# A change to a kernel

A Trainium2 kernel in Tile. Each change is traced through the code before it is run; then its result is given, and at the end why.

## The inputs

From the reference program:

~~~python
D_MODEL = 1024
BATCH = 1
SEQ = 1024
DEPTH = 1
HEAD_DIM = 64
N_MIXERS = 4
GROUP_W = D_MODEL // N_MIXERS
GROUP_HEADS = GROUP_W // HEAD_DIM
CONV_K = 31
GLA_DK = HEAD_DIM // 2
GLA_RANK = 16
GLA_TAU = 16.0
GLA_CHUNK = 64
DIL_PAIRS = ((128, 1), (512, 4), (2048, 16))
DIL_BLOCK = 128
ROPE_THETA = 10000.0
SGU_CHUNK = 128
D_FF = 2816
FFN_CONV_K = 3
EPS = 1e-6
NEG_INF = -1e30
IN_WIDTHS = (
    GROUP_W, GROUP_W,
    GROUP_HEADS * GLA_DK, GROUP_HEADS * GLA_DK,
    GROUP_W, GROUP_W, GLA_RANK,
    GROUP_W, GROUP_W, GROUP_W,
    GROUP_W, GROUP_W,
)
N_IN = sum(IN_WIDTHS)
kernel_name = 'hybrid_four_mixer_block'
_first_inputs = setup_inputs
_narrow_inputs = setup_inputs
~~~

The reference program's inputs, by name, type and shape:

~~~text
x: float32 [1, 1024, 1024]
c: float32 [1, 1024]
ada_w: float32 [1, 1024, 6144]
ada_b: float32 [1, 6144]
ln1_g: float32 [1, 1024]
w_in: float32 [1, 1024, 2576]
conv_w: float32 [1, 31, 256]
conv_b: float32 [1, 256]
cln_g: float32 [1, 256]
cln_b: float32 [1, 256]
gla_w2: float32 [1, 16, 128]
gla_b: float32 [1, 128]
gla_norm_g: float32 [1, 64]
sgu_ln_g: float32 [1, 256]
sgu_ln_b: float32 [1, 256]
sgu_w: float32 [1, 4, 128, 128]
sgu_b: float32 [1, 4, 128]
w_out: float32 [1, 1024, 1024]
ln2_g: float32 [1, 1024]
ffn_up: float32 [1, 1024, 5632]
ffn_conv_w: float32 [1, 3, 5632]
ffn_conv_b: float32 [1, 5632]
ffn_down: float32 [1, 2816, 1024]
lnf_g: float32 [1024]
~~~

## The kernel

This version passes the check below. Parts that the changes do not touch are left out, as marked.

~~~python
from contextlib import ExitStack, contextmanager, nullcontext
import concourse.bass as bass
from concourse import mybir
from concourse._compat import with_exitstack
from concourse.masks import make_identity
F32 = mybir.dt.float32
F32R = mybir.dt.float32r
I32 = mybir.dt.int32
AF = mybir.ActivationFunctionType
ALU = mybir.AluOpType
AX = mybir.AxisListType
P = 128
D = 1024
S = 1024
KT = D // P
NT = S // P
DFF = 2816
FT = DFF // P
CONV_K = 31
EPS = 1e-6
N_M = 15
N_K2 = 5
ADA_1 = ((0,), (1,), (2, 3), (4, 5), (6, 7))
C_AV, C_AG = 0, 256
C_BQ, C_BK, C_BV, C_BG = 512, 640, 768, 1024
C_CQ, C_CK, C_CV = 1296, 1552, 1808
C_DU, C_DV = 2064, 2320
FEAT_COLS = (C_AG + P, C_CQ, C_CK, C_CQ + P, C_CK + P, C_BQ, C_BK)
TOK_COLS = (C_DV, C_DU, C_CV, C_BV)
O_C, O_L1, O_L2, O_CG, O_CB, O_VB, O_GB, O_SB, O_AB = 0, 8, 16, 24, 26, 28, 30, 31, 35
O_CW = 83
O_FW = O_CW + 62
O_FB = O_FW + 132
N_COL = O_FB + 44
@with_exitstack
def trunk(ctx, tc, x, cols, ada_1, ada_2, ada_b, w_a, w_feat, w_tok, w_glr, gla_w2, gla_norm_g,
          sgu_ln_g, sgu_ln_b, sgu_wt, w_out, ffn_up, ffn_down, lnf_g,
          rope_cos, rope_sin, dil_mask, gla_mask, head_mask, out):
    nc = tc.nc
    ve, ac, gp, pe, sy = nc.vector, nc.scalar, nc.gpsimd, nc.tensor, nc.sync
    cst = ctx.enter_context(tc.tile_pool(name="cst", bufs=1))
    big = ctx.enter_context(tc.tile_pool(name="big", bufs=1))
    def t_h(dt=F32R):
        return big.tile([P, 512], dt, tag="h", name="h_t", bufs=32)
    def t_x(dt=F32):
        return big.tile([P, 1024], dt, tag="x1", name="x1_t", bufs=8)
    def t_wf():
        return big.tile([P, 1088], F32, tag="wf", name="wf_t", bufs=2)
    def t_wh():
        return big.tile([P, 1088], F32R, tag="wh", name="wh_t", bufs=4)
    def split(dst_h, dst_l, src, eng):
        ac.copy(dst_h, src)
        eng.tensor_tensor(dst_l, src, dst_h.bitcast(F32), op=ALU.subtract)
    def rsqrt(dst, ss, shape, scale, pool):
        v = pool.tile(shape, F32, tag="rs_v", name="rs_v", bufs=2)
        t = pool.tile(shape, F32, tag="rs_t", name="rs_t", bufs=2)
        ve.tensor_scalar(v, ss, scale, EPS, op0=ALU.mult, op1=ALU.add)
        ve.tensor_scalar(dst.bitcast(I32), v.bitcast(I32), -0.5, 1597463007.0, op0=ALU.mult, op1=ALU.add)
        for _ in range(3):
            ve.tensor_tensor(t, dst, dst, op=ALU.mult)
            ve.scalar_tensor_tensor(t, t, -0.5, v, op0=ALU.mult, op1=ALU.mult)
            ve.scalar_tensor_tensor(dst, t, 1.5, dst, op0=ALU.add, op1=ALU.mult)
    def load_split(src, n, eng=None):
        f = t_wf()
        sy.dma_start(f[:, :n], src)
        h, l = t_wh(), t_wh()
        split(h[:, :n], l[:, :n], f[:, :n], eng or gp)
        return h, l
    def mm3(ps, lh, ll, rh, rl, first, last):
        pe.matmul(ps, ll, rh, start=first, stop=False)
        pe.matmul(ps, lh, rl, start=False, stop=False)
        return pe.matmul(ps, lh, rh, start=False, stop=last)
    def half(g):
        return slice(g * 512, (g + 1) * 512)
    ms = cst.tile([P, NT], F32, name="ms")
    rr = cst.tile([P, NT], F32, name="rr")
    adab1 = cst.tile([P, 2, KT], F32, name="adab1")
    ident = cst.tile([P, P], F32, name="ident")
    make_identity(nc, ident)
    ones = cst.tile([P, P], F32, name="ones")
    gp.memset(ones, 1.0)
    col = cst.tile([P, 384], F32, name="col")
    sy.dma_start(col[:, :N_COL], cols)
    def cc(o, n=1):
        return col[:, o:o + n]
    cond = cst.tile([P, KT], F32, name="cond")
    dec = cst.tile([P, 16], F32, name="dec")
    mod = cst.tile([P, 5, KT], F32, name="mod")
    active = []
    def spawn(g):
        active.append(g)
    def step():
        for g in list(active):
            if next(g, 0) == 0:
                active.remove(g)
    def weave(main, *bgs):
        credit = [0.0] * len(bgs)
        for _ in main:
            for n, (g, rate) in enumerate(bgs):
                credit[n] += rate
                while credit[n] >= 1:
                    credit[n] -= 1
                    next(g, 0)
            step()
    def flush(*gens):
        for g in gens:
            for _ in g:
                step()
        while active:
            step()
    class Weights:
        def __init__(self, srcs):
            self.srcs, self.nd, self.f, self.ready, self.debt = srcs, 0, [], [], 0
        def dma(self):
            if self.nd < len(self.srcs):
                src, n = self.srcs[self.nd]
                f = t_wf()
                sy.dma_start(f[:, :n], src)
                self.f.append((f, n))
                self.nd += 1
        def split(self):
            if not self.f:
                self.dma()
            if self.f:
                f, n = self.f.pop(0)
                h, l = t_wh(), t_wh()
                split(h[:, :n], l[:, :n], f[:, :n], gp)
                self.ready.append((h, l))
                self.dma()
        def get(self):
            if not self.ready:
                self.split()
                self.debt += 1
            return self.ready.pop(0)
        def refill(self):
            yield 1
            if self.debt:
                self.debt -= 1
            else:
                self.split()
    ph1 = ExitStack()
    c1 = ph1.enter_context(tc.tile_pool(name="c1", bufs=1))
    sm1 = ph1.enter_context(tc.tile_pool(name="sm1", bufs=2))
    m1 = ph1.enter_context(tc.tile_pool(name="m1", bufs=1))
    ps1 = ph1.enter_context(tc.tile_pool(name="ps1", bufs=1, space=bass.MemoryType.PSUM))
    def t_m(dt=F32):
        return m1.tile([P, 1024], dt, tag="m", name="m_t", bufs=N_M)
    def p_s():
        return ps1.tile([P, 512], F32, tag="s", name="s_ps", bufs=8)
    def x_load(i):
        sy.dma_start(xt[i], x[i * P:(i + 1) * P, :])
    g1b = c1.tile([P, 1024], F32, name="g1b")
    xt = [t_x() for _ in range(NT)]
    ada_t = {}
    SQ = ((1, 2), (1, 3))
    PM = (4, 0, 0, 0, 0)
    def ada_load(p):
        ada_t[p] = []
        ts = ADA_1[p]
        for q in range(2 * len(ts)):
            f = (t_x() if ts[0] > 3 and q % 2 else t_m())
            sy.dma_start(f, ada_1[2 * ts[0] + q])
            ada_t[p].append(f.rearrange("p (k n) -> p k n", k=4 // len(ts)))
    def ada_block(p, k):
        nk = 4 // len(ADA_1[p])
        return ada_t[p][k // nk][:, k % nk, :]
    def ada_mac(p):
        acc = accs[p] = sm1.tile([P, 512], F32, tag="k2", name="acc1", bufs=N_K2)[:, :256 * len(ADA_1[p])]
        for k in range(PM[p], KT):
            if k == PM[p]:
                r = ve.tensor_scalar(acc, ada_block(p, k), cond[:, k:k + 1], None, op0=ALU.mult)
            else:
                r = ve.scalar_tensor_tensor(acc, ada_block(p, k), cond[:, k:k + 1], acc, op0=ALU.mult, op1=ALU.add)
        mac_last[:] = [r.ins]
    W1 = Weights([(w_a[k], 1024) for k in range(4)] + [(w_feat[FEAT_COLS.index(C_AG + P)], 1024)]
                 + [(w_feat[1], 1024), (w_feat[2], 1024), (w_tok[2, 0], 1024), (w_tok[2, 1], 1024), (w_feat[3], 1024), (w_feat[4], 1024)]
                 + [(w_glr[0], 1088), (w_glr[1], 1088), (w_tok[3, 0], 1024), (w_tok[3, 1], 1024), (w_feat[5], 1024), (w_feat[6], 1024)]
                 + [(w_tok[0, 0], 1024), (w_tok[0, 1], 1024), (w_tok[1, 0], 1024), (w_tok[1, 1], 1024)])
    for i in range(4):
        x_load(i)
    ada_load(0)
    W1.dma()
    ada_load(1)
    for i in range(4, 8):
        x_load(i)
    ada_load(2)
    ac.activation(cond, cc(O_C, 8), AF.Silu)
    ve.tensor_scalar(adab1[:, 0, :], cc(O_AB + 8, 8), 1.0, None, op0=ALU.add)
    ve.tensor_scalar(adab1[:, 1, :], cc(O_AB + 32, 8), 1.0, None, op0=ALU.add)
    def row_scale(tiles, g, outs, pool, on_ac=()):
        rsqrt(rr[:, 4 * g:4 * g + 4], ms[:, 4 * g:4 * g + 4], [P, 4], 1.0 / D, pool)
        for i in range(4):
            r = rr[:, 4 * g + i:4 * g + i + 1]
            if i in on_ac:
                ac.mul(outs[i], tiles[4 * g + i], r)
            else:
                scaled = ve.tensor_scalar(outs[i], tiles[4 * g + i], r, None, op0=ALU.mult)
        return scaled.ins
    @contextmanager
    def after(*ins):
        with ExitStack() as st:
            for i in ins:
                st.enter_context(tc.issue_after(i))
            yield
    def norm_T(rows, k, ps_tile):
        tp = ps_tile()
        for j in range(4):
            pe.transpose(tp[:, j * P:(j + 1) * P], rows[j][:, k * P:(k + 1) * P], ident)
        return tp
    xrT = [t_m() for _ in range(KT)]
    def norm1(g, behind=None):
        xr = xt[4 * g:4 * g + 4]
        for i in range(4):
            m = ms[:, 4 * g + i:4 * g + i + 1]
            if (g, i) in SQ:
                parts = sm1.tile([P, 2], F32, tag="sq2", name="sq2")
                junk = sm1.tile([P, 512], F32, tag="k2", name="junk", bufs=N_K2)
# ... lines 218 to 221 left out
            else:
                with tc.issue_after(behind) if behind else nullcontext():
                    ac.activation(g1b, xr[i], AF.Square, accum_out=m)
        return row_scale(xt, g, xr, sm1, (1, 3))
    def norm1_T(g, ks):
        for k in ks:
            tp = norm_T(xt[4 * g:4 * g + 4], k, p_s)
            (ve.tensor_copy if k in (3, 7) else ac.copy)(xrT[k][:, half(g)], tp)
    hH = [[None, None] for _ in range(KT)]
# ... lines 231 to 233 left out
    def ada_sum(p):
        for n in range(2 * len(ADA_1[p])):
            c = 2 * ADA_1[p][0] + n
            cs = slice(n * P, (n + 1) * P)
            ms_ = [(ada_block(p, k)[:, cs], cond[:, k:k + 1]) for k in range(PM[p])]
            if p in accs:
                ms_.append((accs[p][:, cs], ones[:, 0:1]))
            for i, (w, v) in enumerate(ms_):
                r = pe.matmul(sum_ps[:, c:c + 1], w, v, start=i == 0, stop=i == len(ms_) - 1)
        return r.ins
    def ada_mod(p):
        t0, n = ADA_1[p][0], len(ADA_1[p])
        tp, ks = sum_ps[:, 2 * t0:2 * (t0 + n)], slice(t0, t0 + n)
        ve.tensor_tensor(mod[:, 1, ks], tp[:, 0:n], cc(O_AB + t0, n), op=ALU.add)
        ve.tensor_tensor(mod[:, 0, ks], tp[:, n:2 * n], adab1[:, 0, ks], op=ALU.add)
        ve.tensor_tensor(mod[:, 0, ks], mod[:, 0, ks], cc(O_L1 + t0, n), op=ALU.mult)
    def modulate(ks, g):
        for k in ks:
            hf = xrT[k][:, half(g)]
            hH[k][g], hL[k][g] = t_h(), t_h()
            r = ac.activation(hH[k][g], hf, AF.Identity, bias=mod[:, 1, k:k + 1], scale=mod[:, 0, k:k + 1])
            if g:
                ve.tensor_scalar(hf, hf, mod[:, 0, k:k + 1], mod[:, 1, k:k + 1], op0=ALU.mult, op1=ALU.add)
            else:
                r = ac.activation(hf, hf, AF.Identity, bias=mod[:, 1, k:k + 1], scale=mod[:, 0, k:k + 1])
            gp.tensor_tensor(hL[k][g], hf, hH[k][g].bitcast(F32), op=ALU.subtract)
        return r
    def first(wk, ks, g):
        for k in ks:
            for n in range(3):
                for ft in range(4 - g):
                    cs = slice((k % 2) * 512 + ft * P, (k % 2) * 512 + (ft + 1) * P)
                    r = pe.matmul(a_ps[ft][g], wk[n == 1][:, cs], hL[k][g] if n == 2 else hH[k][g],
                                  start=k == 0 and n == 0, stop=k == KT - 1 and n == 2)
        return r.ins
    sum_ps = p_s()
    ve.memset(sum_ps, 0.0)
    scaled = norm1(0)
    norm1_T(0, range(2))
    with after(scaled):
        ada_mac(0)
        W1.split()
        with after(*mac_last):
            ada_mac(1)
    ada_sum(0)
    wk = W1.get()
    ada_mod(0)
    r0 = modulate(ADA_1[0], 0).ins
    a_ps = [[p_s(), None] for _ in range(4)]
    with after(ada_sum(1)):
# ... lines 284 to 289 left out
    for p in range(1, len(ADA_1)):
# ... lines 291 to 304 left out
        rounded = modulate(ks, 1)
        with tc.issue_after(rounded.ins):
            W1.split()
        if p + 1 < len(ADA_1):
            with after(*mac_last) if p > 1 else after(scaled):
                ada_mac(p + 1)
            ada_sum(p + 1)
        first(wk, ks, 1)
    W1.split()
    def proj_feat(done, halves=(0, 1)):
        wh, wl = W1.get()
# ... lines 316 to 369 left out
    def chain(*gens):
        for g in gens:
            yield from g
# ... lines 373 to 378 left out
    def gate(t, g, val, gt):
        ac.activation(hA[t][:, half(g)], gt, AF.Sigmoid)
        yield 1
        ve.tensor_tensor(hA[t][:, half(g)], val, hA[t][:, half(g)], op=ALU.mult)
# ... lines 383 to 397 left out
    def conv_norm():
        for g in range(2):
            mv = sm1.tile([P, 4, 2], F32, tag="mvD", name="mvA", bufs=2)
            rs = sm1.tile([P, 4], F32, tag="rsD", name="rsA", bufs=2)
            tk = t_m()
            for i in range(0, 4, 2):
# ... lines 404 to 410 left out
                for n in range(2):
                    st = sm1.tile([P, 6], F32, tag="bn", name="bn", bufs=2)
# ... lines 413 to 416 left out
            for i in range(4):
                tv = tk[:, i * 256:(i + 1) * 256]
                ve.tensor_scalar(tv, tv, mv[:, i, 0:1], rs[:, i:i + 1], op0=ALU.subtract, op1=ALU.mult)
            yield 1
            for t in range(2):
# ... lines 422 to 424 left out
                yield 1
                ac.activation(yA[t][:, half(g)], tp, AF.Identity, bias=cc(O_CB + t), scale=cc(O_CG + t))
    def silus():
        for t in range(2):
            ac.activation(yA[t], yA[t], AF.Silu)
            oT[t] = yA[t]
            have.update(((t, 0), (t, 1)))
        for i in range(2):
            ac.activation(sg[i], sg[i], AF.Silu)
            v3 = sg[i].rearrange("p (a e) -> p a e", e=64)
            gp.tensor_tensor(v3, v3, ngb.unsqueeze(1).broadcast_to([P, 16, 64]), op=ALU.mult)
            yield 1
        have.add("sg")
# ... lines 438 to 446 left out
    gp.affine_select(out=wT, in_=wT, pattern=[[0, 4], [1, P]], compare_op=ALU.is_ge, fill=0.0, base=0, channel_multiplier=-1)
    vD, uD = [], []
    def d_v(b, ps):
# ... lines 450 to 458 left out
        mv = sm1.tile([P, 4, 2], F32, tag="mvD", name="mvD", bufs=2)
        rs = sm1.tile([P, 4], F32, tag="rsD", name="rsD", bufs=2)
        for i in range(4):
            st = sm1.tile([P, 6], F32, tag="bn", name="bn", bufs=2)
# ... lines 463 to 465 left out
        for i in range(4):
            vv = v[:, i * 256:(i + 1) * 256]
            ve.tensor_scalar(vv, vv, mv[:, i, 0:1], rs[:, i:i + 1], op0=ALU.subtract, op1=ALU.mult)
        yield 1
        v3 = v.rearrange("p (i n) -> p i n", i=4)
        gp.tensor_tensor(v3, v3, lgb[:, 0:1, :].broadcast_to([P, 4, 256]), op=ALU.mult)
        gp.tensor_tensor(v3, v3, lgb[:, 1:2, :].broadcast_to([P, 4, 256]), op=ALU.add)
    def d_u(b, ps):
# ... lines 474 to 495 left out
        for n in range(2):
# ... lines 497 to 499 left out
            yield 1
            oH[6 + n][q], oL[6 + n][q] = t_h(), t_h()
            split(oH[6 + n][q], oL[6 + n][q], tp, ve)
    cosT, sinT = t_m(), t_m()
    sy.dma_start(cosT, rope_cos)
# ... lines 505 to 507 left out
    def rope(key):
        st = {}
        def done(g, ps):
            if g == 0:
                st["x"], st["y"] = t_m(), t_x()
            X, Y = st["x"], st["y"]
# ... lines 514 to 524 left out
            if key[1] == "0":
                qk[key] = t_m(F32R), t_x(F32R)
                split(*qk[key], Y, gp)
            else:
                qk[key] = Y
        return done
    def c_v(b, ps):
        if b == 0:
            vC.extend([t_m(), t_m()])
        yield 1
        ac.copy(vC[b // 2][:, half(b % 2)], ps)
    conv = conv_taps()
    def gate1(g, ps):
        return gate(1, g, a_ps[1][g], ps)
# ... lines 539 to 545 left out
    def attend(hp, qb):
# ... lines 547 to 552 left out
        mx = sm1.tile([P, 2, 3], F32, tag="mx", name="mx", bufs=4)
        den = mx[:, :, 2]
        scs, ss = [None, None], [None, None]
        def score(hl):
            r = slice(64 * hl, 64 * hl + 64)
            scs[hl] = []
            for c0, c1_ in chunks:
                sc = p_s()
                if hp == 0:
                    mm3(sc[:, :c1_ - c0], q_[0][r, qs], q_[1][r, qs], k_[0][r, c0:c1_], k_[1][r, c0:c1_], True, True)
                else:
                    pe.matmul(sc[:, :c1_ - c0], q_[r, qs], k_[r, c0:c1_], start=True, stop=True)
                scs[hl].append(sc)
        def masked(hl):
            s = ss[hl] = t_m()
            for m, (c0, c1_) in enumerate(chunks):
                mo = 896 - qb * P
                ve.tensor_tensor_reduce(s[:, c0:c1_], scs[hl][m][:, :c1_ - c0], maskT[:, mo + c0:mo + c1_], 1.0, -3e38,
                                        ALU.add, ALU.max, mx[:, hl, m:m + 1])
            if len(chunks) == 2:
                ve.tensor_tensor(mx[:, hl, 0:1], mx[:, hl, 0:1], mx[:, hl, 1:2], op=ALU.max)
            ve.tensor_scalar(mx[:, hl, 0:1], mx[:, hl, 0:1], -0.125, None, op0=ALU.mult)
        def expo(hl):
            s = ss[hl]
            ac.activation(s[:, :n], s[:, :n], AF.Exp, bias=mx[:, hl, 0:1], scale=0.125, accum_out=den[:, hl:hl + 1])
        def normed(hl):
            ve.reciprocal(den[:, hl:hl + 1], den[:, hl:hl + 1])
            if hl == 0:
                gp.tensor_tensor(ss[hl][:, :n], ss[hl][:, :n], den[:, hl:hl + 1].broadcast_to([P, n]), op=ALU.mult)
            else:
                ac.mul(ss[hl][:, :n], ss[hl][:, :n], den[:, hl:hl + 1])
# ... lines 584 to 596 left out
        for b0 in range(0, qb + 1, 4):
            nb = min(4, qb + 1 - b0)
            pts = []
            for hl in range(2):
# ... lines 601 to 603 left out
                pt = sm1.tile([P, 512], F32, tag="k2", name="pt", bufs=N_K2)
# ... lines 605 to 620 left out
    def attention(order):
        for hp, qb in order:
            spawn(attend(hp, qb))
            yield 1
    ngb = c1.tile([P, 64], F32, name="ngb")
    sy.dma_start(ngb, gla_norm_g.rearrange("a b -> (a b)").partition_broadcast(P))
    w2 = c1.tile([16, P], F32, name="w2")
    sy.dma_start(w2, gla_w2)
    gm = c1.tile([P, P], F32, name="gm")
    sy.dma_start(gm, gla_mask)
    bd = c1.tile([P, 256], F32, name="bd")
# ... lines 632 to 649 left out
    def glr_done(i, ps):
        yield 1
        ac.copy(sg[i // 4][:, (i % 4) * 256:(i % 4 + 1) * 256], ps[:, 0:256])
        lrs = sm1.tile([P, 16], F32, tag="lrs", name="lrs", bufs=2)
        ve.tensor_copy(lrs, ps[:, 256:272])
        yield 1
        tp = p_s()
        pe.transpose(tp[0:16, 0:P], lrs, ident)
        yield 1
        ve.tensor_copy(gt["lr"][0:16, i * P:(i + 1) * P], tp[0:16, 0:P])
        if i == NT - 1:
            spawn(gates())
    def gates():
        gY, gE, rst = t_m(), t_m(), gt["lr"]
        for g in range(2):
# ... lines 665 to 667 left out
            ve.tensor_scalar(gY[:, half(g)], tp, cc(O_GB), None, op0=ALU.add)
            ac.activation(gE[:, half(g)], tp, AF.Abs, bias=cc(O_GB))
        gp.memset(rst, 1.0)
        gp.memset(rst[:, 0:1024:64], 0.0)
        ac.activation(gE, gE, AF.Exp, scale=-1.0)
        ac.activation(gE, gE, AF.Ln, bias=1.0)
        yield 1
        ve.scalar_tensor_tensor(gY, gY, 0.0, gE, op0=ALU.min, op1=ALU.subtract)
        bc = gE
        ve.tensor_tensor_scan(bc, rst, gY, 0.0, ALU.mult, ALU.add)
        b3 = bc.rearrange("p (c t) -> p c t", t=64)
        ee = rst
        ve.tensor_tensor(ee.rearrange("p (c t) -> p c t", t=64), b3[:, :, 63:64].broadcast_to([P, 16, 64]), b3, op=ALU.subtract)
        yield 1
        eq, ek = gY, t_m()
        ac.activation(eq, bc, AF.Exp, scale=1.0 / 16)
        ac.activation(ee, ee, AF.Exp, scale=1.0 / 16)
        ac.activation(ek, bc, AF.Exp, scale=-1.0 / 16)
        ac.activation(dec, bc[:, 63:1024:64], AF.Exp, scale=1.0 / 16)
        gt.update(eq=eq, ek=ek, ee=ee)
    def b_q(g, ps):
        yield 1
        e = gt["eq"][:, half(g)]
        ve.scalar_tensor_tensor(e, ps, 32 ** -0.5, e, op0=ALU.mult, op1=ALU.mult)
    def b_k(g, ps):
        yield 1
        for n in ("ek", "ee"):
            e = gt[n][:, half(g)]
            ve.tensor_tensor(e, ps, e, op=ALU.mult)
    def b_v(b, ps):
        if b == 0:
            vB.extend([t_x(), t_x()])
        yield 1
        ac.copy(vB[b // 2][:, half(b % 2)], ps)
    ada_flat = ada_b.rearrange("a b -> (a b)")
    def ada_rest(sec, bc=None):
        for blk in range(4):
            c0 = sec * 1024 + blk * 256
            acc = sm1.tile([P, 256], F32, tag="k1", name="acc2", bufs=4)
            for q in range(4):
                f = sm1.tile([P, 2, 256], F32, tag="k2", name="ad2", bufs=N_K2)
# ... lines 709 to 716 left out
            if bc is not None:
                adb = sm1.tile([P, 256], F32, tag="k1", name="adb", bufs=4)
# ... lines 719 to 725 left out
            else:
# ... lines 727 to 729 left out
                for j in range(2):
                    k = blk * 2 + j
                    if sec != 4:
                        ve.tensor_tensor(mod[:, sec if sec == 3 else 4, k:k + 1], tp[:, j:j + 1], cc(O_AB + sec * 8 + k), op=ALU.add)
                    else:
                        ve.scalar_tensor_tensor(mod[:, 2, k:k + 1], tp[:, j:j + 1], adab1[:, 1, k:k + 1],
                                                cc(O_L2 + k), op0=ALU.add, op1=ALU.mult)
    def modulations():
        yield from ada_rest(2, g1b)
        have.add("g1")
        yield from chain(ada_rest(3), ada_rest(4), ada_rest(5))
# ... lines 741 to 745 left out
    def split_o(kt, g):
        oH[kt][g], oL[kt][g] = t_h(), t_h()
        src = oT[kt][0][:, half(oT[kt][1])] if kt in (2, 3) else oT[kt][:, half(g)]
        split(oH[kt][g], oL[kt][g], src, gp if kt % 2 else ve)
    attz, kvz = [], []
    kez = c1.tile([P, 2, 2, P], F32, name="kez")
    gmb = gm.bitcast(I32).unsqueeze(1).broadcast_to([P, 4, P])
    bdm = bd.bitcast(I32).unsqueeze(1).broadcast_to([P, 2, 256])
    def gla_tiles():
        attz.extend([t_m(), t_m()])
        kvz.append(t_m().rearrange("p (a n) -> p a n", a=2))
        for z in (attz[0], attz[1], kvz[0], kez):
            gp.memset(z, 0.0)
    state = [None]
    def gla_att(q):
        for h in range(4):
            hs = slice(32 * h, 32 * h + 32)
            pa_ = p_s()
            for j in range(4):
                ts = slice((4 * q + j) * P, (4 * q + j + 1) * P)
                pe.matmul(pa_[:, j * P:(j + 1) * P], gt["ek"][hs, ts], gt["eq"][hs, ts], start=True, stop=True)
            at = attz[h // 2][:, half(h % 2)]
            ve.copy_predicated(at.rearrange("p (j n) -> p j n", j=4), gmb, pa_.rearrange("p (j n) -> p j n", j=4))
            if h % 2:
                yield 1
    def gla_tile(q, j, ob):
        T = 4 * q + j
        tp = p_s()
# ... lines 774 to 785 left out
        for c in range(2):
            sts.append(state[0])
            st = sm1.tile([P, 256], F32, tag="k1", name="st", bufs=4)
# ... lines 789 to 807 left out
    def gla(q):
# ... lines 809 to 817 left out
        gp.tensor_tensor(ob, ob, sg[q], op=ALU.mult)
        ss = sm1.tile([P, 16], F32, tag="ssB", name="ssB", bufs=2)
        ve.tensor_reduce(ss, sq.rearrange("p (a e) -> p a e", e=64), axis=AX.X, op=ALU.add)
        rB = sm1.tile([P, 16], F32, tag="rB", name="rB", bufs=2)
        rsqrt(rB, ss, [P, 16], 1.0 / 64, sm1)
        o3 = ob.rearrange("p (a e) -> p a e", e=64)
        ve.tensor_tensor(o3, o3, rB.unsqueeze(2).broadcast_to([P, 16, 64]), op=ALU.mult)
# ... lines 825 to 828 left out
        for n in range(2):
# ... lines 830 to 837 left out
            else:
                oH[2 + n][q], oL[2 + n][q] = t_h(), t_h()
                split(oH[2 + n][q], oL[2 + n][q], tp, ve)
    def splits(pairs):
        for kt, g in pairs:
            while (kt, g) not in have:
                yield 1
            split_o(kt, g)
            yield 1
    def delay(n, g):
        for _ in range(n):
            yield 1
        yield from g
    def linear():
        gla_tiles()
        yield from chain(gla(0), gla(1))
# ... lines 854 to 859 left out
    while "g1" not in have:
        next(ada)
        step()
    x1 = [None] * NT
    KORD = ((0, 1), (4, 5), (6, 7), (2, 3))
    WO = [(q, a) for _ in range(2) for q in range(2) for a in range(4)]
    def out_weights(q, a):
        wo.append(load_split(w_out[q, a], 1024))
    wo = []
    def out_more():
        yield 1
        if WO:
            out_weights(*WO.pop(0))
    def out_proj(g):
        x_again(g)
        for q in range(2):
            pos = [p_s() for _ in range(4)]
            for a in range(4):
                wh, wl = wo.pop(0)
                for i in range(4):
                    ts = slice(i * P, (i + 1) * P)
                    for n, kt in enumerate(KORD[a]):
                        mm3(pos[i], oH[kt][g][:, ts], oL[kt][g][:, ts], wh[:, half(n)], wl[:, half(n)],
                            a == 0 and n == 0, a == 3 and n == 1)
# ... lines 884 to 888 left out
    def out_done(ii, cs, po):
        yield 1
        t = sm1.tile([P, 512], F32, tag="k2", name="mix", bufs=N_K2)
        ve.tensor_tensor(t, po, g1b[:, cs], op=ALU.mult)
        gp.tensor_tensor(x1[ii][:, cs], x1[ii][:, cs], t, op=ALU.add)
    def x_again(g):
        for i in range(4 * g, 4 * g + 4):
            x1[i] = t_x()
            sy.dma_start(x1[i], x[i * P:(i + 1) * P, :])
    h2H = [[None, None] for _ in range(KT)]
    h2L = [[None, None] for _ in range(KT)]
    dr = ctx.enter_context(tc.tile_pool(name="dr", bufs=1, space=bass.MemoryType.DRAM))
    x1d = [dr.tile([P, 1024], F32, name=f"x1d{i}") for i in range(NT)]
    hd = [dr.tile([P, 512], F32, name=f"hd{k}") for k in range(KT)]
    def norm2_col(g, k, xr, hf, ps):
        tp = norm_T(xr, k, ps)
        ve.tensor_scalar(hf, tp, mod[:, 2, k:k + 1], mod[:, 3, k:k + 1], op0=ALU.mult, op1=ALU.add)
    def norm2(g):
        xr = [t_m() for _ in range(4)]
        for i in range(4):
            ac.activation(xr[i], x1[4 * g + i], AF.Square, accum_out=ms[:, 4 * g + i:4 * g + i + 1])
        row_scale(x1, g, xr, sm1)
        for i in range(4 * g, 4 * g + 4):
            sy.dma_start(x1d[i], x1[i])
        yield 1
        for k in range(KT):
            hf = sm1.tile([P, 512], F32, tag="k2", name="hf", bufs=N_K2)
            norm2_col(g, k, xr, hf, p_s)
            h2H[k][g], h2L[k][g] = t_h(), t_h()
            split(h2H[k][g], h2L[k][g], hf, gp if k % 2 else ve)
            sy.dma_start(hd[k], hf)
            yield 1
    out_weights(*WO.pop(0))
    out_weights(*WO.pop(0))
    for _ in range(4):
        next(lin, 0)
        step()
    sp = splits([(kt, 0) for kt in (2, 3)] + [(kt, 1) for kt in (4, 5, 0, 1)])
    for _ in range(2):
        next(sp, 0)
        next(lin, 0)
        step()
    weave(out_proj(0), (lin, 0.59), (sp, 0.7), (ada, 2.2))
    flush(lin, sp, ada)
    n0 = norm2(0)
    weave(out_proj(1), (n0, 0.75))
    flush(n0)
    ph1.close()
    ph2 = ctx.enter_context(tc.tile_pool(name="ph2", bufs=1, reuse_waits="tile"))
    ps2 = ctx.enter_context(tc.tile_pool(name="ps2", bufs=1, space=bass.MemoryType.PSUM, reuse_waits="tile"))
    def p_c(tag="c", bufs=1):
        return ps2.tile([P, 512], F32, tag=tag, name=tag + "_ps", bufs=bufs)
    def p_a():
        return p_c("a", 2)
    def p_e():
        return p_c("e")
    def p_y():
        return ps2.tile([P, 1024], F32, tag="y", name="y_ps", bufs=2)
    def t_4(dt=F32, name="m4_t"):
        return ph2.tile([P, 1024], dt, tag="m4", name=name, bufs=7)
    def t_t(dt=F32R):
        return ph2.tile([P, 512], dt, tag="ht", name="ht_t", bufs=24)
    def lo(t):
        return t[:, 0:512]
    def hi(t):
        return t[:, 512:1024]
    def up_conv(f, z, y):
        ac.activation(y, z, AF.Identity, bias=cc(O_FB + f), scale=cc(O_FW + 88 + f))
        for n in (1, 2):
            ve.scalar_tensor_tensor(y[:, n:], z[:, :S - n], cc(O_FW + 88 - 44 * n + f), y[:, n:], op0=ALU.mult, op1=ALU.add)
    NJ = FT // 2
    pd = [{} for _ in range(NJ)]
    wt = [{} for _ in range(NJ)]
    even = []
    def gated(f, ya, yb):
        pt = t_x()
        ac.activation(pt, ya, AF.Silu)
        ve.tensor_tensor(ya, pt, yb, op=ALU.mult)
        yield 1
        ac.copy(pt, ya)
        j, d = f // 2, pd[f // 2]
        if f % 2 == 0:
            d["11"] = dr.tile([P, 512], F32, name=f"p11_{j}")
            s_ = t_4()
            ve.tensor_tensor(lo(s_), lo(ya), hi(pt), op=ALU.subtract)
            even.append((pt, s_))
            yield 1
            sy.dma_start(d["11"], lo(pt))
            return
        pe_, s3 = even.pop(0)
        po, ps_ = dr.tile([P, 1024], F32, name=f"po_{j}"), [dr.tile([P, 1024], F32, name=f"ps{n}_{j}") for n in range(2)]
        d.update({"12": lo(po), "22": hi(po), "S1": lo(ps_[0]), "S2": hi(ps_[0]), "S3": lo(ps_[1]), "S4": hi(ps_[1])})
        s1 = t_4()
        ve.tensor_tensor(lo(s1), hi(pe_), hi(ya), op=ALU.add)
        ve.tensor_tensor(hi(s1), hi(ya), lo(s3), op=ALU.subtract)
        ve.tensor_tensor(hi(s3), lo(ya), hi(s1), op=ALU.subtract)
        yield 1
        sy.dma_start(po, pt)
        yield 1
        sy.dma_start(ps_[0], s1)
        yield 1
        sy.dma_start(ps_[1], s3)
    def weight_sums(j):
        we, wo_ = t_x(), t_x()
        for t, f in ((we, 2 * j), (wo_, 2 * j + 1)):
            sy.dma_start(t, ffn_down[f * P:(f + 1) * P, :])
        yield 1
        yield 1
        ve.tensor_tensor(lo(we), hi(we), lo(we), op=ALU.subtract)
        yield 1
        ve.tensor_tensor(hi(we), hi(wo_), hi(we), op=ALU.subtract)
        yield 1
        ve.tensor_tensor(hi(wo_), hi(wo_), lo(we), op=ALU.subtract)
        yield 1
        ve.tensor_tensor(lo(wo_), lo(wo_), hi(wo_), op=ALU.subtract)
        yield 1
        de, do = dr.tile([P, 1024], F32, name=f"we_{j}"), dr.tile([P, 1024], F32, name=f"wo_{j}")
        sy.dma_start(de, we)
        sy.dma_start(do, wo_)
        wt[j] = {"T1": lo(de), "T3": hi(de), "T4": lo(do), "T2": hi(do)}
    T = {n: [None] * 4 for n in ("11", "21", "22", "T1", "T2", "T3", "T4")}
    for k in range(4):
        T["11"][k] = (h2H[k][0], h2L[k][0])
        T["21"][k] = (h2H[k + 4][0], h2L[k + 4][0])
    ops, pairs, za = {}, {}, {}
    EARLY = 7
    def early_weights(f):
        a = t_4() if f in (2, 3) else t_wf()
        sy.dma_start(a[:, :1024], ffn_up[f])
        for p, s in (("P1", lo(a)), ("P2", hi(a))):
            if f in (2, 3):
                ops[f, p] = t_t(), t_t()
            else:
                t = t_wh()
                ops[f, p] = lo(t), hi(t)
            split(*ops[f, p], s, ve if f < 4 else gp)
    def raw_weights(f):
        if f < FT:
            r = pairs[f] = dict(a=t_4(), b=t_4())
            sy.dma_start(r["a"], ffn_up[f])
            sy.dma_start(r["b"], ffn_up[FT + f])
    def left(f, p):
        r = pairs[f]
        a, b = r["a"], r["b"]
        if "s12" not in r:
            r["s12"] = t_wf()
            s1, s2 = lo(r["s12"]), hi(r["s12"])
            gp.tensor_tensor(s1, lo(b), hi(b), op=ALU.add)
            gp.tensor_tensor(s2, s1, lo(a), op=ALU.subtract)
        if p == "P7":
            r["s34"] = t_wf()
            gp.tensor_tensor(lo(r["s34"]), lo(a), lo(b), op=ALU.subtract)
        if p == "P3":
            gp.tensor_tensor(hi(r["s34"]), hi(a), hi(r["s12"]), op=ALU.subtract)
        src = dict(P1=lambda: lo(a), P2=lambda: hi(a), P6=lambda: hi(r["s12"]), P5=lambda: lo(r["s12"]),
                   P7=lambda: lo(r["s34"]), P3=lambda: hi(r["s34"]), P4=lambda: hi(b))[p]()
        t = t_wh()
        ops[f, p] = lo(t), hi(t)
        split(*ops[f, p], src, gp)
    SEQ = ("P1", "P2", "P6", "P5", "P7", "P3", "P4")
    RIGHT = dict(P1="11", P2="21", P6="T2", P5="T1", P7="T3", P3="22", P4="T4")
    def chain_mm(ps, lh, ll, rh, rl, start, stop):
        pe.matmul(ps, ll, rh, start=start, stop=False, skip_group_check=True)
        pe.matmul(ps, lh, rl, start=False, stop=False, skip_group_check=True)
        return pe.matmul(ps, lh, rh, start=False, stop=stop, skip_group_check=True)
    def product(ps, f, p, start):
        th, tl = ops.pop((f, p))
        for k in range(4):
            rh, rl = T[RIGHT[p]][k]
            ks = slice(k * P, (k + 1) * P)
            chain_mm(ps, th[:, ks], tl[:, ks], rh, rl, start and k == 0, k == 3)
    banks = {}
    def early_1(*fs):
        for f in fs:
            za[f], banks[f] = t_x(), p_a()
            product(banks[f], f, "P1", True)
            ac.copy(hi(za[f]), banks[f])
    def early_2(*fs):
        for f in fs:
            product(banks[f], f, "P2", False)
            ac.copy(lo(za[f]), banks[f])
    raw = {}
    tps = [p_c, p_e, lambda: lo(p_y()), lambda: lo(p_y())]
    hfs = {}
    def token_rows(n):
        tp = [norm_T(x1[4:], k, tps[2 * (n % 2) + m]) for m, k in enumerate((n, n + 4))]
        b12, b22 = hfs[n] = [t_t(F32) if n < 3 else ph2.tile([P, 512], F32, tag="k2", name="hf2", bufs=2) for _ in range(2)]
        sc, sh = (mod[:, r, n + 4:n + 5] for r in (2, 3))
        ac.activation(b12, tp[0], AF.Identity, bias=dsh[:, n:n + 1], scale=mod[:, 2, n:n + 1])
        ac.activation(b22, tp[1], AF.Identity, bias=sh, scale=sc)
        ve.scalar_tensor_tensor(b12, tp[1], sc, b12, op0=ALU.mult, op1=ALU.subtract)
    def token_split(name, n, src, tile, eng):
        T[name][n] = tile(), tile()
        split(*T[name][n], src, eng)
    def block_T2(n):
        b11 = lo(raw[n])
        ve.tensor_tensor(b11, b11, hfs[n][0], op=ALU.add)
        token_split("T2", n, b11, t_t, ve)
    def block_T1(n):
        token_split("22", n, hfs[n][1], t_h, gp)
        ve.tensor_tensor(hfs[n][1], hfs[n][1], lo(raw[n]), op=ALU.subtract)
        token_split("T1", n, hfs[n][1], t_t, ve if n % 2 else gp)
    def block_T3(n):
        token_split("T3", n, hfs[n][0], t_t, gp)
    def block_T4(n):
        b21 = hi(raw[n])
        ve.tensor_tensor(b21, b21, lo(raw[n]), op=ALU.subtract)
        token_split("T4", n, b21, t_h, ve if n % 2 else gp)
    dsh = ph2.tile([P, 32], F32, name="dsh")[:, 0:4]
    ve.tensor_tensor(dsh, mod[:, 3, 0:4], mod[:, 3, 4:8], op=ALU.subtract)
    for f in range(2):
        early_weights(f)
    for i in range(4, NT):
        junk = p_y()
        ac.activation(junk, x1[i], AF.Square, accum_out=ms[:, i:i + 1])
        sy.dma_start(x1d[i], x1[i])
    row_scale(x1, 1, x1[4:], ph2)
    early_weights(2)
    for n in range(4):
        raw[n] = t_4()
        sy.dma_start(lo(raw[n]), hd[n])
        sy.dma_start(hi(raw[n]), hd[n + 4])
    early_1(0, 1)
    early_2(0, 1)
    early_weights(3)
    early_weights(4)
    token_rows(0)
    early_1(2, 3)
    token_rows(1)
    block_T2(0)
    early_2(2, 3)
    early_weights(5)
    token_rows(2)
    block_T2(1)
    early_1(4)
    token_rows(3)
    block_T2(2)
    block_T2(3)
    early_2(4)
    early_weights(6)
    early_1(5, 6)
    for n in range(4):
        block_T1(n)
    for n in range(4):
        block_T3(n)
    for n in range(4):
        block_T4(n)
    early_2(5, 6)
    def gate_rows():
        g = t_4()
        for n in range(2):
            dg = t_x()
            tp = p_e()
            for j in range(4):
                gp.tensor_scalar(dg[:, j * P:(j + 1) * P], ident, mod[:, 4, 4 * n + j:4 * n + j + 1], None, op0=ALU.mult)
            for j in range(4):
                js = slice(j * P, (j + 1) * P)
                pe.matmul(tp[:, js], ones, dg[:, js], start=True, stop=True)
            ac.copy(g[:, half(n)], tp)
        return g
    SEQ2 = SEQ
    LEFT2 = dict(P1="11", P2="12", P6="S2", P5="S1", P7="S3", P3="S4", P4="22")
    RIGHT2 = dict(P6="T2", P5="T1", P7="T3", P4="T4")
    PLAIN2 = dict(P1=(0, 0), P2=(1, 0), P3=(1, 1))
    PART = dict(P1=(0, 0), P2=(0, 0), P6=(0, 1), P5=(1, 1), P7=(1, 1), P3=(0, 1), P4=(1, 0))
    todo2 = [(p, j) for p in SEQ2 for j in range(NJ)]
    raw2, ops2 = {}, {}
    def load2(n):
        if n >= len(todo2):
            return
        p, j = todo2[n]
        r = raw2[n] = t_wf() if n % 4 == 3 and n > 11 else t_4()
        sy.dma_start(lo(r), pd[j][LEFT2[p]])
        if p in RIGHT2:
            src = wt[j][RIGHT2[p]]
        else:
            odd, c = PLAIN2[p]
            src = ffn_down[(2 * j + odd) * P:(2 * j + odd + 1) * P, c * 512:(c + 1) * 512]
        sy.dma_start(hi(r), src)
    def split2(n):
        if n >= len(todo2):
            return
        r = raw2.pop(n)
        ops2[n] = t_t(), t_t(), t_h(), t_h()
        split(*ops2[n][:2], lo(r), ve)
        split(*ops2[n][2:], hi(r), gp)
    LEAD, LOADS2, LEAD2 = 3, 10, 8
    todo = [(f, p) for f in range(FT) for p in SEQ[2 if f < EARLY else 0:]]
    raw_weights(0)
    for n in range(LEAD):
        left(*todo[n])
    last_f, sums = None, iter(range(NJ))
    for n, (f, p) in enumerate(todo):
        if f != last_f:
            last_f = f
            raw_weights(f + 1)
            if f not in za:
                za[f] = t_x()
            zb, ba = t_x(), p_a()
        if n + LEAD < len(todo):
            left(*todo[n + LEAD])
        if p == "P5" and f >= EARLY and (f - EARLY) * NJ // 13 != (f - EARLY + 1) * NJ // 13 and f < EARLY + 13:
            spawn(weight_sums(next(sums)))
        if p in ("P1", "P6", "P7", "P4"):
            if p == "P6" and f < EARLY:
                ac.copy(ba, hi(za[f]))
            product(ba, f, p, p == "P1")
            ac.copy(dict(P1=lo(za[f]), P6=hi(za[f]), P7=hi(zb), P4=lo(zb))[p], ba)
            if p == "P7":
                ve.tensor_tensor(hi(zb), bc_, hi(zb), op=ALU.add)
        elif p == "P5":
            bc_ = p_c()
            product(bc_, f, p, True)
            ve.tensor_tensor(hi(za[f]), bc_, hi(za[f]), op=ALU.add)
        else:
            be = p_e()
            product(be, f, p, True)
            dst = lo(za[f]) if p == "P2" else hi(za[f])
            ve.tensor_tensor(dst, be, dst, op=ALU.add)
        if p == "P3":
            ya = p_y()
            up_conv(f, za[f], ya)
        if p == "P4":
            yb = p_y()
            up_conv(FT + f, zb, yb)
            spawn(gated(f, ya, yb))
        if f == FT - 2 and p == "P4":
            g2b = gate_rows()
        left_ = len(todo) - n - 1
        if left_ < LOADS2:
            load2(LOADS2 - 1 - left_)
        if left_ < LEAD2:
            split2(LEAD2 - 1 - left_)
        step()
    ssq = ph2.tile([P, NT, 4], F32, name="ssq")
    lnf = []
    def norm_scale():
        t = t_4()
        lnf.append(t)
        sy.dma_start(t, lnf_g.rearrange("a b -> (a b)").partition_broadcast(P))
        yield 1
        yield 1
        yield 1
        ve.tensor_scalar(t, t, -1.0 / 8192, None, op0=ALU.mult)
    def final_rows():
        for i in range(4):
            ac.activation(p_y(), x1[i], AF.Square, accum_out=ms[:, i:i + 1])
        yield 1
        rsqrt(rr[:, 0:4], ms[:, 0:4], [P, 4], 1.0 / D, ph2)
        ve.tensor_scalar(rr[:, 0:4], rr[:, 0:4], -8192.0, None, op0=ALU.mult)
        yield 1
        for i in range(4):
            r = rr[:, i:i + 1]
            if i % 2:
                ac.mul(x1[i], x1[i], r)
                gp.tensor_tensor(x1[i], x1[i], lnf[0], op=ALU.mult)
            else:
                ve.scalar_tensor_tensor(x1[i], x1[i], r, lnf[0], op0=ALU.mult, op1=ALU.mult)
            yield 1
            if i:
                sy.dma_start(out[(i - 1) * P:i * P, :], x1[i - 1])
        yield 1
        sy.dma_start(out[3 * P:4 * P, :], x1[3])
    def final(i, nh, again):
        ss = ssq[:, i, :]
        cs = half(nh)
        junk = t_h(F32)
        ac.activation(junk, x1[i][:, cs], AF.Square, accum_out=ss[:, 0:1])
        (ve if again else gp).tensor_tensor(x1[i][:, cs], x1[i][:, cs], lnf[0][:, cs], op=ALU.mult)
        yield 1
        ve.tensor_scalar(ss[:, nh + 1:nh + 2], ss[:, 0:1], 1.0 / D, ss[:, 2 - nh:3 - nh] if again else EPS, op0=ALU.mult, op1=ALU.add)
        if again:
            v, w, u = ss[:, nh + 1:nh + 2], rr[:, i:i + 1], ss[:, 3:4]
            ve.tensor_scalar(w.bitcast(I32), v.bitcast(I32), -0.5, 1597463007.0, op0=ALU.mult, op1=ALU.add)
            for c in (1.0, -2.0, 16.0):
                ve.scalar_tensor_tensor(u, w, v, w, op0=ALU.mult, op1=ALU.mult)
                ve.scalar_tensor_tensor(w, u, 3.0 * c * c, w, op0=ALU.subtract, op1=ALU.mult)
            ac.mul(x1[i][:, half(1 - nh)], x1[i][:, half(1 - nh)], w)
            ve.tensor_scalar(x1[i][:, cs], x1[i][:, cs], w, None, op0=ALU.mult)
            sy.dma_start(out[i * P:(i + 1) * P, :], x1[i])
    def evict(p, i, ps):
        th, c = PART[p]
        ii, cs = 4 * th + i, half(c)
        t = t_h(F32)
        ve.tensor_tensor(t, ps, g2b[:, cs], op=ALU.mult)
        yield 1
        (ve if p == "P4" else gp).tensor_tensor(x1[ii][:, cs], x1[ii][:, cs], t, op=ALU.add)
        yield 1
        if p == "P7":
            yield from final(ii, 1, False)
        if p == "P3" and i == 3:
            yield from final_rows()
        if p == "P4":
            yield from final(ii, 0, True)
    def evict_now(p, i, ps):
        g = evict(p, i, ps)
        next(g)
        active.append(g)
    def mm_block(n, i, ps, start):
        lh, ll, rh, rl = ops2[n]
        js = slice(i * P, (i + 1) * P)
        chain_mm(ps, lh[:, js], ll[:, js], rh, rl, start, todo2[n][1] == NJ - 1)
    TAIL = 7
    for n, (p, j) in enumerate(todo2):
        load2(n + LOADS2)
        split2(n + LEAD2)
        if p == "P1":
            if 1 <= j <= NT:
                x1[j - 1] = t_x()
                sy.dma_start(x1[j - 1], x1d[j - 1])
            if j == 0:
                xa = [p_a(), p_c(), p_a(), p_e()]
        if p == "P2" and j == 2:
            spawn(norm_scale())
        if p in ("P2", "P5") and j == 0:
            ys = [p_y(), p_y()]
            xb = [lo(ys[0]), hi(ys[0]), lo(ys[1]), hi(ys[1])]
        bank = xb if p in ("P2", "P5", "P3") else xa
        start = p in ("P1", "P2", "P5") and j == 0
# ... lines 1308 to 1363 left out
def kernel(**inputs):
# ... lines 1365 to 1369 left out
    for name, a in host_arrays(inputs).items():
        arrays[f"in_{name}"] = a
        args.append(nc.dram_tensor(f"in_{name}", a.shape, mybir.dt.from_np(a.dtype), kind="ExternalInput").ap())
    out = nc.dram_tensor("out", (S, D), F32, kind="ExternalOutput").ap()
# ... lines 1374 to 1378 left out
~~~

## The check

Each version is built for the chip and then run in the instruction-level simulator with its race detector on. The run must end, and the outputs must be finite and agree with the reference within bounds. A version can fail by a data race, a semaphore race, a deadlock, NaN or inf, wrong values, a read of memory that it has not written, or a refusal by the build. The simulator fills memory that was never written with NaN and refuses most reads of bytes that still belong to an earlier tile. Tile gives a tile its slot at its first write; tiles of one tag take their slots in the order in which the code first writes them, while other ready work may be reordered; a deadlock over slots is found when the kernel is built.

## Change 1, to the kernel above

~~~diff
--- before.py
+++ after.py
@@ -50,7 +50,7 @@
         return big.tile([P, 1088], F32R, tag="wh", name="wh_t", bufs=4)
     def split(dst_h, dst_l, src, eng):
         ac.copy(dst_h, src)
-        eng.tensor_tensor(dst_l, src, dst_h.bitcast(F32), op=ALU.subtract)
+        return eng.tensor_tensor(dst_l, src, dst_h.bitcast(F32), op=ALU.subtract)
     def rsqrt(dst, ss, shape, scale, pool):
         v = pool.tile(shape, F32, tag="rs_v", name="rs_v", bufs=2)
         t = pool.tile(shape, F32, tag="rs_t", name="rs_t", bufs=2)
@@ -1067,42 +1067,43 @@
         for f in fs:
             product(banks[f], f, "P2", False)
             ac.copy(lo(za[f]), banks[f])
-    raw = {}
-    tps = [p_c, p_e, lambda: lo(p_y()), lambda: lo(p_y())]
-    hfs = {}
+    raw, tok = {}, {}
     def token_rows(n):
-        tp = [norm_T(x1[4:], k, tps[2 * (n % 2) + m]) for m, k in enumerate((n, n + 4))]
-        b12, b22 = hfs[n] = [t_t(F32) if n < 3 else ph2.tile([P, 512], F32, tag="k2", name="hf2", bufs=2) for _ in range(2)]
-        sc, sh = (mod[:, r, n + 4:n + 5] for r in (2, 3))
-        ac.activation(b12, tp[0], AF.Identity, bias=dsh[:, n:n + 1], scale=mod[:, 2, n:n + 1])
-        ac.activation(b22, tp[1], AF.Identity, bias=sh, scale=sc)
-        ve.scalar_tensor_tensor(b12, tp[1], sc, b12, op0=ALU.mult, op1=ALU.subtract)
+        if n in (0, 3):
+            d, s_ = p_c(), p_e()
+        else:
+            y = p_y()
+            d, s_ = lo(y), hi(y)
+        b22 = t_t(F32) if n < 2 else ph2.tile([P, 512], F32, tag="k2", name="hf2", bufs=2)
+        tok[n] = d, s_, b22
+        for k, t, o in ((n, d, d), (n + 4, s_, b22)):
+            norm_T(x1[4:], k, lambda: t)
+            ac.activation(o, t, AF.Identity, bias=mod[:, 3, k:k + 1], scale=mod[:, 2, k:k + 1])
+        ve.tensor_tensor(d, b22, d, op=ALU.subtract)
     def token_split(name, n, src, tile, eng):
         T[name][n] = tile(), tile()
-        split(*T[name][n], src, eng)
+        return split(*T[name][n], src, eng).ins
     def block_T2(n):
-        b11 = lo(raw[n])
-        ve.tensor_tensor(b11, b11, hfs[n][0], op=ALU.add)
-        token_split("T2", n, b11, t_t, ve)
+        d, s_, b22 = tok[n]
+        token_split("T3", n, d, t_t, ve)
+        ve.tensor_tensor(d, lo(raw[n]), d, op=ALU.add)
+        return token_split("T2", n, d, t_t, ve)
     def block_T1(n):
-        token_split("22", n, hfs[n][1], t_h, gp)
-        ve.tensor_tensor(hfs[n][1], hfs[n][1], lo(raw[n]), op=ALU.subtract)
-        token_split("T1", n, hfs[n][1], t_t, ve if n % 2 else gp)
-    def block_T3(n):
-        token_split("T3", n, hfs[n][0], t_t, gp)
+        d, s_, b22 = tok[n]
+        b21 = hi(raw[n])
+        ve.tensor_tensor(s_, b22, d, op=ALU.subtract)
+        ve.tensor_tensor(b21, b21, d, op=ALU.subtract)
+        token_split("22", n, b22, t_h, gp)
+        token_split("T1", n, s_, t_t, ve)
     def block_T4(n):
-        b21 = hi(raw[n])
-        ve.tensor_tensor(b21, b21, lo(raw[n]), op=ALU.subtract)
-        token_split("T4", n, b21, t_h, ve if n % 2 else gp)
-    dsh = ph2.tile([P, 32], F32, name="dsh")[:, 0:4]
-    ve.tensor_tensor(dsh, mod[:, 3, 0:4], mod[:, 3, 4:8], op=ALU.subtract)
+        token_split("T4", n, hi(raw[n]), t_h, gp)
     for f in range(2):
         early_weights(f)
     for i in range(4, NT):
         junk = p_y()
         ac.activation(junk, x1[i], AF.Square, accum_out=ms[:, i:i + 1])
         sy.dma_start(x1d[i], x1[i])
-    row_scale(x1, 1, x1[4:], ph2)
+    row_scale(x1, 1, x1[4:], ph2, on_ac=(1, 3))
     early_weights(2)
     for n in range(4):
         raw[n] = t_4()
@@ -1121,16 +1122,15 @@
     token_rows(2)
     block_T2(1)
     early_1(4)
+    block_T1(0)
     token_rows(3)
     block_T2(2)
     block_T2(3)
     early_2(4)
     early_weights(6)
     early_1(5, 6)
-    for n in range(4):
+    for n in range(1, 4):
         block_T1(n)
-    for n in range(4):
-        block_T3(n)
     for n in range(4):
         block_T4(n)
     early_2(5, 6)
~~~

### Trace

1. The diff, hunk by hunk.
- `split` now returns the subtract instruction; no buffer changes.
- `token_rows`: `d`, `s_` are PSUM views [128, 512] fp32: tags "c" and "e" (bufs=1) for n = 0, 3, the halves of one `p_y()` tile (tag "y", bufs=2) for n = 1, 2. `b22` is tag "ht" for n < 2, ph2 tag "k2" (bufs=2) for n = 2, 3. `d` is modulated in place, then `d = b22 - d`.
- `block_T2` splits T3 from `d`, adds `lo(raw[n])`, splits T2.
- `block_T1` writes `s_` and `hi(raw[n])`, splits "22" (gp) and T1 (ve).
- `block_T3` and `dsh` go; `block_T4` only splits `hi(raw[n])` on gp.
- `row_scale` moves rows 1, 3 to ScalarE.
- `block_T1(0)` moves before `token_rows(3)`; the loop runs n = 1..3.

2. Values. Old code: `b12 = tp0*sc_n + (sh_n - sh_{n+4})`, then `b12 = tp1*sc - b12`, which is B22 - B12 with B12 = tp0*sc_n + sh_n and B22 = tp1*sc + sh. Old T3 = B22 - B12, T2 = b11 + T3, T1 = B22 - T2, T4 = b21 - T2, since `lo(raw[n])` held T2 after `block_T2`. New code: `d` = B12, then `b22 - d` = T3, then `lo(raw[n]) + d` = T2, `s_ = b22 - d` = T1, `b21 - d` = T4. All five blocks agree. `T[name][n]` is set for T1, T2, T3, T4, "22", n = 0..3, before the `todo` loop reads them.

3. `norm_T(x1[4:], k, lambda: t)` calls the lambda at once, so `t` is `d` for k = n and `s_` for k = n + 4. Four transposes write columns 0:128 to 384:512, the full 512 columns, before the activation reads them. `s_` is read into `b22` before `ve.tensor_tensor(s_, b22, d, ...)` overwrites it; Tile orders that on the tile.

4. Operand legality. Does a vector instruction take two PSUM tensor inputs? The Trainium skill, PSUM — Partial Sum Buffer, allows at most one.
- `ve.tensor_tensor(d, b22, d)`, `(d, lo(raw[n]), d)`, `(s_, b22, d)`, `(b21, b21, d)`: one PSUM input each, the other in SBUF; PSUM outputs are fp32, 4 bytes.
- `split` of `d` and `s_`: `ac.copy` from PSUM, then the subtract on `ve` with `src` in PSUM and `dst_h` in SBUF.
- gp touches `b22` ("ht" or "k2") and `hi(raw[n])` ("m4"), SBUF only.
No operand is illegal.

5. Bank conflicts. For n = 1, 2, `lo(y)` and `hi(y)` are 2 KiB each, one bank each. ScalarE and VectorE both read `d`, but the subtract reads `dst_h`, so it follows the copy; Tile serializes same-bank pairs of engines within a tile. Banks total c 1, e 1, a 2, y 2×2 = 8, unchanged.

6. PSUM slots. Tag "c": tile n=0 is last read in `block_T1(0)` (`b21 - d`); tag "e": last read by the T1 split there. Both precede `token_rows(3)` in code, the reason for the move. The n=3 tiles end in `block_T1(3)`, before `bc_ = p_c()` and `be = p_e()`. Tag "y": four `junk` tiles have no reader, then y(n=1), y(n=2) hold both slots until `block_T1(1)`, `block_T1(2)`; the next `p_y()` is `ya` in the `todo` loop. That closes provided those `block_T1` calls get their own tiles, which step 7 counts.

7. Tag "ht", bufs=24, in order of first write:
- 1–4: `early_weights(2)` ops; 5–8: `early_weights(3)` ops.
- 9: `b22`(0); 10: `b22`(1).
- 11–14: T3(0), T2(0); 15–18: n=1; 19–20: T1(0).
- 21–24: T3(2), T2(2); 25–28: T3(3), T2(3); 29–34: T1(1), T1(2), T1(3).
The 24 T tiles stay live through the `todo` loop, so every one of tiles 1–10 must be released before tile 34 is written. Tile k+24 needs k releases in all. Tiles 1–8 are read by `early_1(2, 3)` and `early_2(2, 3)`, which need no later "ht" tile: 25–32 are served. Tile 9 is last read by the "22" split in `block_T1(0)`, which needs two "h" tiles; tile 10 by the "22" split in `block_T1(1)`. Tiles 33, 34 come in `block_T1(3)`, after both. With k2, `b22`(2) and `b22`(3) take exactly two slots. The count fits with zero spare, as in the old code (8 + 6 + 24, same 24 long-lived). Later `split2` tiles wait for T tiles released as the last f finishes, with the same 24 live.

8. Tag "h", bufs=32. Live at the start of phase 2: `h2H`, `h2L` for g=0, 16 tiles. "22" adds 8, T4 adds 8: 32. The `oH`/`oL` tiles are last read by `out_proj(1)`, which does not depend on phase 2. The earlier "22"(0) split therefore gets slots, and the total equals the bufs.

9. Tag "m4", bufs=7: `early_weights(2)` tile, `raw[0..3]`, `early_weights(3)` tile: 6. `raw[n]` lasts until `block_T4(n)`. `raw_weights(0)` then takes two, one free at once and others freed after the splits of f = 2, 3. `lo(raw[n])` is now only read, after its `dma_start` from `hd[n]`; `hi(raw[n])` is loaded from `hd[n + 4]` before `block_T1` updates it.

10. Neighbours on ScalarE. The T3/T2 copies wait on DVE results; `early_1`/`early_2` use tag "a" (bufs=2) and "x1", untouched. Tag "x1" (8): x1[0..3] freed after `norm2(0)`, x1[4..7] held until `token_rows(3)`, za[0..3] take four, za[4] needs a fifth. `early_1(4)` precedes `token_rows(3)` in code, so `ac.copy(hi(za[4]))` waits for an x1 row, which frees after the transposes of `token_rows(3)`. Those transposes now wait for tags "c" and "e", released by `block_T1(0)`. Does `block_T1(0)` need anything behind za[4]? It needs "h" and "ht" slots (steps 7, 8), `raw[0]`, `b22`(0); none depends on za[4]. Ready work may be reordered, so its `ac.copy` calls can run ahead of the blocked copy. The chain is block_T1(0) → transposes(3) → x1[4..7] released → za[4]; no cycle. Bank "a" of f=4 waits meanwhile, and `early_2(4)` follows.

11. `row_scale(..., on_ac=(1, 3))`: `ac.mul` in place on x1[5], x1[7] with `rr` columns 5, 7; i = 0, 2 set `scaled`, so `scaled.ins` is defined. The `x1d` stores read the rows first, ordered by Tile. Removing `dsh` leaves no reader.

12. Weighing. Values match, operands are legal, slot counts fit exactly. The riskiest new access is the transposes of `token_rows(3)` into tags "c" and "e" while za[4] waits for an x1 slot; `block_T1(0)` placed before `token_rows(3)` closes it. A build-time slot deadlock is the remaining possibility; the forecast is a pass.

Verdict before the run: it passes the check (chance of passing: 80 in 100).

### Result

The version passed the check. It also gave the right result on a Trainium2 chip.

## Why change 1 passed

A near version deadlocked:

~~~text
DeadlockException: Deadlock detected!
Tile y_ps_5143 (needed by I-5145, InstMatmult from kernel.py::208) is waiting for a slot of tag 'y' of pool 'ps2' (bufs=2); all of that tag's slots are held by y_ps_5050, y_ps_5106.
Tile x1_t_5128 (needed by I-5142, InstTensorCopy from kernel.py::1065) is waiting for a slot of tag 'x1' of pool 'big' (bufs=8); all of that tag's slots are held by x1_t_4462, x1_t_4464, x1_t_4466, x1_t_4468, x1_t_4932, x1_t_4947, x1_t_5020, x1_t_5035.
Tile a_ps_5211 (needed by I-5212, InstMatmult from kernel.py::1051) is waiting for a slot of tag 'a' of pool 'ps2' (bufs=2); all of that tag's slots are held by a_ps_5129, a_ps_5196.
[cut]
~~~

From that version to this one:

~~~diff
--- before.py
+++ after.py
@@ -1070,5 +1070,5 @@
     raw, tok = {}, {}
     def token_rows(n):
-        if n == 0:
+        if n in (0, 3):
             d, s_ = p_c(), p_e()
         else:
@@ -1094,7 +1094,7 @@
         ve.tensor_tensor(s_, b22, d, op=ALU.subtract)
         ve.tensor_tensor(b21, b21, d, op=ALU.subtract)
+        token_split("22", n, b22, t_h, gp)
         token_split("T1", n, s_, t_t, ve)
     def block_T4(n):
-        token_split("22", n, tok[n][2], t_h, gp)
         token_split("T4", n, hi(raw[n]), t_h, gp)
     for f in range(2):
@@ -1123,4 +1123,5 @@
     block_T2(1)
     early_1(4)
+    block_T1(0)
     token_rows(3)
     block_T2(2)
@@ -1129,5 +1130,5 @@
     early_weights(6)
     early_1(5, 6)
-    for n in range(4):
+    for n in range(1, 4):
         block_T1(n)
     for n in range(4):
~~~

The change keeps `d` and `s_` in PSUM until `block_T1(n)` has read them, so each `token_rows(n)` holds its banks far longer than before. Tag "y" has `bufs=2`, tags "c" and "e" one slot each.

In the near version `if n == 0:` sent n = 1, 2, 3 to `p_y()`: three live tiles for two slots. The message shows a "y" tile wanted at line 208, the transpose in `norm_T`, and numbered just after the copy into `za[4]` (I-5142) that `early_1(4)` makes, so it is the tile of `token_rows(3)`; the tiles of n = 1 and 2 hold both slots. Those end only in `block_T1(1)` and `block_T1(2)`. T1 tiles are of tag "ht", and the code writes them after T3(3) and T2(3), which need `token_rows(3)`. Tiles of one tag are first written in code order (the check's rule), so this is a cycle. The "x1" wait likely follows from it: `za[4]` needs one of `x1[4:]`, which those transposes still read; the "a" wait sits behind that.

`if n in (0, 3):` leaves two "y" tiles. `block_T1(0)` before `token_rows(3)` releases "c" and "e" and puts T1(0) ahead of T3(3) in "ht" order; without that move the same cycle would form on "e", which `s_` of n = 0 holds until the T1(0) split (not run). The "22" split also moved from `block_T4` to `block_T1`; the printed lines of the message name no wait on it.

The trace in hindsight. Step 6 decided it: two long-lived "y" tiles for two slots, and "c" and "e" released in `block_T1(0)` before `token_rows(3)`. Steps 7 and 10 closed the "ht" order and the `za[4]` chain. The recount gives 34 "ht" tiles with 24 long-lived, 32 "h" tiles, 6 "m4" tiles, 8 banks. Step 7's remark on the later `split2` tiles and step 8's release of `oH`/`oL` in `out_proj(1)` rested partly on left-out lines. The pass settles step 12's doubt of a slot deadlock at build.

To carry over. When a change keeps intermediates in PSUM tiles until a later block reads them, count the live tiles of each tag against `bufs` at every first write. Then check that the block releasing a slot needs no tile of another tag that the code writes after tiles of that same tag which need the waiting block.
